# A change to a kernel

A Trainium2 kernel in Tile. Each change is traced through the code before it is run; then its result is given, and at the end why.

## The inputs

From the reference program:

~~~python
D_MODEL = 1024
BATCH = 1
SEQ = 2048
DEPTH = 1
DEC_BATCH = 8
DEC_SEQ = 1
PAST_LEN = 16384
PAGE_SIZE = 128
BRANCH_WIDTH = D_MODEL // 2
SSM_WIDTH = BRANCH_WIDTH
SSM_GROUP = 16
SSM_GROUPS = SSM_WIDTH // SSM_GROUP
SSM_STATE = 64
POOL_WIDTH = BRANCH_WIDTH
POOL_WINDOWS = (2, 4, 8, 16)
POOL_GROUPS = len(POOL_WINDOWS)
POOL_GROUP_WIDTH = POOL_WIDTH // POOL_GROUPS
POOL_HIST = max(POOL_WINDOWS) - 1
N_MEM = 256
MEM_HEADS = 4
MEM_HEAD_DIM = BRANCH_WIDTH // MEM_HEADS
MEM_WIDTH = MEM_HEADS * MEM_HEAD_DIM
N_BRANCH = 3
IN_WIDTH = SSM_WIDTH + POOL_WIDTH + MEM_WIDTH + N_BRANCH * D_MODEL
D_FF = -(-(8 * D_MODEL) // (3 * 256)) * 256
RMS_EPS = 1e-6
DT_MIN = 1e-3
DT_MAX = 1e-1
kernel_name = "hybrid_s5_pool_memxattn_step"
~~~

The reference program's inputs, by name, type and shape:

~~~text
x_prompt: float32 [1, 2048, 1024]
x_sample: float32 [8, 1, 1024]
mem_prompt: float32 [1, 256, 1024]
cache_mem_k: float32 [1, 8, 256, 4, 128]
cache_mem_v: float32 [1, 8, 256, 4, 128]
state_ssm_re: float32 [1, 8, 32, 64]
state_ssm_im: float32 [1, 8, 32, 64]
state_pool: float32 [1, 8, 15, 512]
g_mix_pre: float32 [1, 1024]
g_mix_post: float32 [1, 1024]
g_ffn_pre: float32 [1, 1024]
g_ffn_post: float32 [1, 1024]
g_mem: float32 [1, 1024]
w_in: float32 [1, 1024, 4608]
w_kv: float32 [1, 1024, 1024]
ssm_lam_re: float32 [1, 32, 64]
ssm_lam_im: float32 [1, 32, 64]
ssm_log_dt: float32 [1, 32]
ssm_b_re: float32 [1, 32, 64, 16]
ssm_b_im: float32 [1, 32, 64, 16]
ssm_c_re: float32 [1, 32, 16, 64]
ssm_c_im: float32 [1, 32, 16, 64]
ssm_d: float32 [1, 512]
ssm_w_glu: float32 [1, 512, 512]
ssm_b_glu: float32 [1, 512]
pool_w: float32 [1, 4, 128, 128]
pool_scale: float32 [1, 512]
w_branch_up: float32 [1, 3, 512, 1024]
w_out: float32 [1, 1024, 1024]
w_ffn_in: float32 [1, 1024, 5632]
w_ffn_out: float32 [1, 2816, 1024]
~~~

## The kernel

This version passes the check below. Parts that the changes do not touch are left out, as marked.

~~~python
import math
from contextlib import ExitStack
import numpy as np
import concourse.bass as bass
import concourse.bacc as bacc
import concourse.tile as tile
from concourse import mybir
from concourse.bass_utils import run_bass_kernel_spmd
from concourse.masks import make_identity
F32 = mybir.dt.float32
F32R = mybir.dt.float32r
I32 = mybir.dt.int32
# ... lines 13 to 15 left out
MUL, ADD, SUB = ALU.mult, ALU.add, ALU.subtract
P = 128
SEQ = 2048
DM = 1024
KD = DM // P
TQ = 512
NQ = SEQ // TQ
NCK = TQ // 4
NS = 8
QS = 1
BW = 512
NB = BW // P
DFF = 2816
NF = DFF // P
FCH = (6, 6, 5, 5)
FOFF = (0, 6, 12, 17)
NMEM = 256
NH = 4
W520 = TQ + NS
EPS = 1e-6
# ... lines 36 to 64 stand in the diff
        return NB * P
    if key[0] == "fo":
        return FCH[key[1]] * P
    return KD * P
def trunk(ctx, tc, nc, I, O):
    V, S, G, T = nc.vector, nc.scalar, nc.gpsimd, nc.tensor
    pool = ctx.enter_context(tc.tile_pool(name="sb", bufs=1))
# ... lines 72 to 79 stand in the diff
        return f"{tag}_{uid[0]}"
    def slot(tag, dt=F32):
        n = nm(tag)
        return pool.tile([P, SIZE.get(tag, W520)], dt, tag=tag, name=n, bufs=BUFS[tag])
    def small(shape, tag, bufs=1, dt=F32):
        n = nm(tag)
        return pool.tile(shape, dt, tag=tag, name=n, bufs=bufs)
    def psum():
        n = nm("pa")
        return psp.tile([P, 512], F32, tag="pa", name=n, bufs=6)
    def psum2():
        n = nm("pb")
        return psp.tile([P, 512], F32, tag="pb", name=n, bufs=2)
    def dram(shape, name):
        return drp.tile(shape, F32, tag=name, name=name, bufs=1)
    def f(ap):
        return ap.bitcast(F32)
    def split(dst_hi, dst_lo, src):
        S.activation(dst_hi, src, AF.Copy)
        V.tensor_tensor(dst_lo, src, f(dst_hi), SUB)
    def blocks(q):
        return [(0, 256), (256, 264)] if q == QS else [(0, 512)]
    def width(q):
        return W520 if q == QS else TQ
    ident = small([P, P], "ident")
    make_identity(nc, ident)
    ones = small([P, P], "ones")
# ... lines 107 to 109 left out
    g_pre, g_post, g_fpre, g_fpost, g_mem = (gv[:, i, :] for i in range(5))
# ... lines 111 to 117 left out
    carry = [small([P, 16], "carry_re"), small([P, 16], "carry_im")]
    for c in carry:
        V.memset(c, 0.0)
    d_kt = dram([P, NH * NMEM], "d_kt")
    d_v = dram([P, 2 * BW], "d_v")
    d_ops = dram([4, 7, P, 512], "d_ops")
# ... lines 124 to 132 stand in the diff
        n = _ncols(key)
        raw = slot("wr")
        if key[0] == "KT":
            src = d_kt
        elif key[0] == "V":
            src = d_v
        else:
            src = I["w_all"][_WIDX[key]]
        nc.sync.dma_start(raw[:, :n], src[:, :n])
        hi, lo = slot("wh", F32R), slot("wl", F32R)
        split(hi[:, :n], lo[:, :n], raw[:, :n])
        wstate["buf"][i] = (hi, lo)
    def wget(*key):
        i = wstate["cur"]
        assert seq[i] == key, (seq[i], key)
        while wstate["emit"] <= min(i + AHEAD, len(seq) - 1):
            w_emit(wstate["emit"])
            wstate["emit"] += 1
        wstate["cur"] += 1
        return wstate["buf"].pop(i)
    def mm3(out, wh, wl, rh, rl, start, stop):
        T.matmul(out, lhsT=wh, rhs=rh, start=start, stop=False)
        T.matmul(out, lhsT=wh, rhs=rl, start=False, stop=False)
        T.matmul(out, lhsT=wl, rhs=rh, start=False, stop=stop)
    def mmk(q, ps, w, act, off=0, first=True, last=True):
        hi, lo = w
        nk = len(act)
        bl = blocks(q)
        for k in range(nk):
            sl = slice(off + k * P, off + (k + 1) * P)
            st, sp = first and k == 0, last and k == nk - 1
            ah, al = act[k]
            for p_, (o, n) in zip(ps, bl):
                T.matmul(p_[:, :n], lhsT=hi[:, sl], rhs=ah[:, o:o + n], start=st, stop=False)
                T.matmul(p_[:, :n], lhsT=hi[:, sl], rhs=al[:, o:o + n], start=False, stop=False)
            for p_, (o, n) in zip(ps, bl):
                T.matmul(p_[:, :n], lhsT=lo[:, sl], rhs=ah[:, o:o + n], start=False, stop=sp)
    def pst(q):
# ... lines 171 to 196 stand in the diff
            xt = load_x(q, k)
            if k == 0:
                S.activation(st[:, :n], xt[:, :n], AF.Square)
            else:
# ... lines 201 to 209 stand in the diff
            V.scalar_tensor_tensor(t[:, :n], xt[:, :n], g_pre[:, k:k + 1], rb[:, :n], MUL, MUL)
# ... lines 211 to 217 stand in the diff
            nc.sync.dma_start(mt[i][:, :512], I["mem_t"][:, i, :])
        st, sq = slot("tmp"), slot("tmp")
        S.activation(st[:, :512], mt[0][:, :512], AF.Square)
        for i in range(1, 4):
            sq = slot("tmp")
# ... lines 223 to 225 left out
        rb = slot("rb")
# ... lines 227 to 250 left out
        for i in range(4):
            wh, wl = wget("wv", i)
# ... lines 253 to 260 left out
        for m in range(2):
            t = slot("tmp")
            S.activation(t[:, :BW], pv[m], AF.Copy)
# ... lines 264 to 270 stand in the diff
        V.scalar_tensor_tensor(r, k, -0.693359375, src, MUL, ADD)
        V.scalar_tensor_tensor(r, k, 2.12194440e-4, r, MUL, ADD)
        V.tensor_scalar(p, r, 1.0 / 5040.0, None, MUL)
        for c in (1.0 / 720, 1.0 / 120, 1.0 / 24, 1.0 / 6, 0.5, 1.0):
            V.scalar_tensor_tensor(p, p, c, r, ADD, MUL)
# ... lines 276 to 282 stand in the diff
        for bits in (5, 13, 21):
            c = math.floor(rest * 2.0 ** bits) / 2.0 ** bits
# ... lines 285 to 303 left out
    def s5_params():
        lam = small([P, 3, 16], "lam")
        nc.sync.dma_start(lam, I["lam"])
        lr, li, ld = (lam[:, i, :] for i in range(3))
# ... lines 308 to 314 stand in the diff
        V.tensor_tensor(th[:, 0, :], li, dt_, MUL)
        for m in range(1, 9):
            V.tensor_scalar(th[:, m, :], th[:, 0, :], float(2 ** m), None, MUL)
        mg = small([P, 2, 16], "mg")
# ... lines 319 to 354 left out
    def s5_operators(pre):
# ... lines 356 to 358 left out
        eye = small([P, 16], "eye")
        nc.sync.dma_start(eye, I["eye16"])
# ... lines 361 to 366 stand in the diff
            br_, bi_, cr_, ci_ = (pr[:, i] for i in range(4))
            wk = slot("tmp")
            wv = wk[:, :512].rearrange("p (w r c) -> p w r c", w=8, r=4)
            t0, t1, bbr, bbi = (wv[:, i] for i in range(4))
# ... lines 371 to 380 left out
            for k in range(1, 4):
                a_r, a_i = apow[k]
                V.tensor_tensor(t0, bbr, bc(a_r, g), MUL)
                V.tensor_tensor(t1, bbi, bc(a_i, g), MUL)
                V.tensor_tensor(Bv[0][:, :, 3 - k, :], t0, t1, SUB)
# ... lines 386 to 403 stand in the diff
            ps = psum2()
# ... lines 405 to 410 left out
            dg = kt[:, 64:128].rearrange("p (r c) -> p r c", r=4)
# ... lines 412 to 419 stand in the diff
                    n = 16 * (t + 1)
# ... lines 421 to 426 stand in the diff
                a_r, a_i = apow[t + 1]
                V.tensor_tensor(t0, cr_, bc(a_r, g), MUL)
                V.tensor_tensor(t1, ci_, bc(a_i, g), MUL)
                V.tensor_tensor(Wv[0][:, :, t, :], t0, t1, SUB)
                V.tensor_tensor(t0, cr_, bc(a_i, g), MUL)
                V.tensor_tensor(t1, ci_, bc(a_r, g), MUL)
# ... lines 433 to 447 stand in the diff
            S3 = ts_[:, :512].rearrange("p (r n) -> p r n", r=4)
            sl4 = slice(4 * g, 4 * g + 4)
            V.tensor_copy(C3[:, :, 0], cs[:, 2, sl4])
            V.tensor_copy(S3[:, :, 0], sn[:, 2, sl4])
            for j in range(7):
                n = 1 << j
                cb = cs[:, 2 + j, sl4].unsqueeze(2).to_broadcast([P, 4, n])
                sb_ = sn[:, 2 + j, sl4].unsqueeze(2).to_broadcast([P, 4, n])
# ... lines 456 to 469 stand in the diff
        for i in range(4):
            wh, wl = wget("us", i)
            for kk in range(2):
                k = 2 * i + kk
                sl = slice(kk * BW, (kk + 1) * BW)
                hi, lo = h[k]
                st, sp = k == 0, k == KD - 1
                outs = [(ps[s], slice(s * P, (s + 1) * P)) for s in range(4)]
                if pss is not None:
                    outs.append((pss[:NS, :], slice(TQ, W520)))
                for o, cs_ in outs:
                    T.matmul(o, lhsT=hi[:, cs_], rhs=wh[:, sl], start=st, stop=False)
                    T.matmul(o, lhsT=hi[:, cs_], rhs=wl[:, sl], start=False, stop=False)
                    T.matmul(o, lhsT=lo[:, cs_], rhs=wh[:, sl], start=False, stop=sp)
        U = [slot("U") for _ in range(4)]
        for s in range(4):
            for g in range(4):
                dst = U[g][:, :512].rearrange("p (x s c) -> p x s c", x=8, s=4)[:, :, s, :]
                src = ps[s][:, g * P:(g + 1) * P].rearrange("p (x c) -> p x c", x=8)
                if g % 2:
                    S.activation(dst, src, AF.Copy)
                else:
# ... lines 492 to 514 stand in the diff
            for i in range(4):
# ... lines 516 to 521 stand in the diff
        V.tensor_tensor(t0, Sn, e[1], MUL)
# ... lines 523 to 546 stand in the diff
        for i in range(4):
            sl = slice(i * P, (i + 1) * P)
# ... lines 549 to 572 stand in the diff
            uv = u[:NS, :512].rearrange("p (x s c) -> p x s c", x=8, s=4)
            G.memset(u[:NS, :512], 0.0)
            V.tensor_copy(uv[:, :, s, :], us[:, g * P:(g + 1) * P].rearrange("p (x c) -> p x c", x=8))
            pu = psum2()
# ... lines 577 to 581 left out
        h0 = small([P, 2, 4, NS], "h0", 1)
# ... lines 583 to 588 left out
        ev = pe[:, :8 * NS].rearrange("p (c r b) -> p c r b", c=2, r=4)
        hn = small([P, 2, 4, NS], "hn", 1)
        tt_ = small([P, 2, 4, NS], "hnt", 1)
        gs = slice(4 * g, 4 * g + 4)
# ... lines 593 to 596 left out
        V.tensor_tensor(hn[:, 0], hn[:, 0], ev[:, 0], ADD)
        V.tensor_tensor(hn[:, 1], h0[:, 1], a_r, MUL)
        V.tensor_tensor(tt_[:, 1], h0[:, 0], a_i, MUL)
# ... lines 600 to 623 stand in the diff
        for i in range(2):
            w = wget("gl", i)
            for mi in range(2):
                m = 2 * i + mi
                ps = pst(q)
                mmk(q, ps, w, act, off=mi * NB * P)
                t = slot("tmp")
                for p_, sl in each(q, ps):
                    S.activation(t[:, sl], p_, AF.Sigmoid, bias=bglu[:, m:m + 1])
                V.tensor_tensor(t[:, :n], t[:, :n], yT[m][:, :n], MUL)
                hi, lo = slot("br", F32R), slot("br", F32R)
                split(hi[:, :n], lo[:, :n], t[:, :n])
                out.append((hi, lo))
        return out
    def pool_project(q, m, h):
        n = width(q)
        w = wget("up", m)
        ps = pst(q)
        mmk(q, ps, w, h)
        pbt = slot("tmp")
        pb = pbt[:, :528].rearrange("p (s c) -> p s c", s=4)
        for i, (p_, (o, nn)) in enumerate(zip(ps, blocks(q))):
# ... lines 646 to 669 left out
        pd = slot("tmp")
        V.scalar_tensor_tensor(pd[:, :TQ].rearrange("p (s c) -> p s c", s=4), A[:, :, 4:132], 1.0 / win,
                               pb[:, :, 4:132], MUL, SUB)
        if q == QS:
# ... lines 674 to 676 left out
            nc.sync.dma_start(O["sp"][:, m], hs[:, :, 1:16])
            sm = small([P, NS], "sm", 2)
            V.tensor_reduce(sm, hs[:, :, 16 - win:16], AX, ADD)
            V.scalar_tensor_tensor(pd[:, TQ:W520], sm, 1.0 / win, hs[:, :, 15], MUL, SUB)
        hi, lo = slot("PT", F32R), slot("PT", F32R)
        split(hi[:, :n], lo[:, :n], pd[:, :n])
        return hi, lo
    def pool_mix(q, m, pd, w):
        ps = pst(q)
        mmk(q, ps, w, [pd], off=m * P)
        hi, lo = slot("br", F32R), slot("br", F32R)
        sc = pscale[:, m:m + 1]
        for p_, sl in each(q, ps):
            S.activation(hi[:, sl], p_, AF.Copy, scale=sc)
            V.scalar_tensor_tensor(lo[:, sl], p_, sc, f(hi[:, sl]), MUL, SUB)
        return hi, lo
    def q_project(q, m, h, qs):
        w = wget("uq", m)
        ps = pst(q)
        mmk(q, ps, w, h)
        hi, lo = slot("br", F32R), slot("br", F32R)
        for p_, sl in each(q, ps):
            e = min(sl.stop, TQ)
            nn = e - sl.start
            S.activation(hi[:, sl.start:e], p_[:, :nn], AF.Copy)
            V.tensor_tensor(lo[:, sl.start:e], p_[:, :nn], f(hi[:, sl.start:e]), SUB)
# ... lines 703 to 713 stand in the diff
                ts_ = slice((2 * half + j) * P, (2 * half + j + 1) * P)
                o = ps[:, j * NMEM:(j + 1) * NMEM]
                T.matmul(o, lhsT=hi[:, ts_], rhs=KT[0][:, ks], start=True, stop=False)
# ... lines 717 to 722 left out
            for j in range(2):
                sl = slice(j * NMEM, (j + 1) * NMEM)
                S.activation(e[:, sl], ps[:, sl], AF.Exp, bias=mx[:, j:j + 1], scale=SCALE, accum_out=mx[:, 2 + j:3 + j])
            V.reciprocal(mx[:, 4:6], mx[:, 2:4])
# ... lines 727 to 736 stand in the diff
        for mt in range(2):
            vs = slice(mt * BW + m * P, mt * BW + (m + 1) * P)
            mm3(po, Vw[0][:, vs], Vw[1][:, vs], pT[2 * mt][:, :TQ], pT[2 * mt + 1][:, :TQ], mt == 0, mt == 1)
# ... lines 740 to 746 stand in the diff
        S.activation(qrow, pt[:NH * NS, :P], AF.Copy)
        nc.sync.dma_start(d_qs, qrow)
        sc = small([P, 2, NS, NH], "sc")
        qv = d_qs.rearrange("(h b) d -> b h d", b=NS)
        for b in range(NS):
            qb = slot("xr")
            nc.sync.dma_start(qb[:, :512].rearrange("p (h d) -> p h d", h=NH),
                              qv[b].unsqueeze(0).to_broadcast([P, NH, P]))
            for mt in range(2):
                kc = slot("xr")
# ... lines 757 to 762 stand in the diff
        mx = small([NH * NS, 4], "smx")
        V.tensor_reduce(mx[:, 0:1], pp[:NH * NS, :NMEM], AX, ALU.max)
        V.tensor_scalar(mx[:, 0:1], mx[:, 0:1], -SCALE, None, MUL)
        e = small([NH * NS, NMEM], "se_s")
        S.activation(e, pp[:NH * NS, :NMEM], AF.Exp, bias=mx[:, 0:1], scale=SCALE, accum_out=mx[:, 1:2])
# ... lines 768 to 773 stand in the diff
            for hp in range(2):
                pb = slot("xr")
                nc.sync.dma_start(pb[:, :512].rearrange("p (h m) -> p h m", h=2),
                                  dv[b, 2 * hp:2 * hp + 2].unsqueeze(0).to_broadcast([P, 2, NMEM]))
                vc = slot("xr")
# ... lines 779 to 842 stand in the diff
        for m in range(KD):
            w = wget("wo", m)
            ps = pst(q)
            mmk(q, ps, w, mg)
# ... lines 847 to 886 stand in the diff
            wa = wget("fa", fi)
            pa = pst(q)
            mmk(q, pa, wa, h2)
# ... lines 890 to 905 stand in the diff
            mmk(q, ps, w, ft)
            if c == 0:
                z.append(slot("acc"))
            for p_, sl in each(q, ps):
                if c == 0:
# ... lines 911 to 952 stand in the diff
_OUTS = {
    "y_t": (NQ, P, KD, TQ), "ys_t": (P, KD, NS), "hp": (P, 2, 16), "pp": (P, NB, 4, 4),
    "mk": (P, NH, NMEM), "mv": (P, 2, BW), "hs": (P, 2, 16, NS), "sp": (P, NB, NS, 15),
# ... lines 956 to 1025 left out
def kernel(**inputs):
    arrays = _pack({k: np.asarray(v) for k, v in inputs.items()})
    nc = bacc.Bacc("TRN2", target_bir_lowering=False, num_devices=1)
    I = {k: nc.dram_tensor("in_" + k, v.shape, F32, kind="ExternalInput").ap() for k, v in arrays.items()}
# ... lines 1030 to 1037 left out
    pp = o["pp"].transpose(3, 2, 1, 0).reshape(16, BW)[1:].reshape(1, 1, 15, BW)
    mk = o["mk"].transpose(2, 1, 0).reshape(1, 1, NMEM, NH, P)
    mv = o["mv"].reshape(P, 2, NH, P).transpose(1, 0, 2, 3).reshape(1, 1, NMEM, NH, P)
    hs = [o["hs"][:, i].reshape(2, 64, 16, NS).transpose(3, 2, 0, 1).reshape(1, NS, 32, 64) for i in range(2)]
    sp = o["sp"].transpose(2, 3, 1, 0).reshape(1, NS, 15, BW)
    return tuple(np.ascontiguousarray(v) for v in (y, ys, hp[0], hp[1], pp, mk, mv, hs[0], hs[1], sp))
~~~

## The check

Each version is built for the chip and then run in the instruction-level simulator with its race detector on. The run must end, and the outputs must be finite and agree with the reference within bounds. A version can fail by a data race, a semaphore race, a deadlock, NaN or inf, wrong values, a read of memory that it has not written, or a refusal by the build. The simulator fills memory that was never written with NaN and refuses most reads of bytes that still belong to an earlier tile. Tile gives a tile its slot at its first write; tiles of one tag take their slots in the order in which the code first writes them, while other ready work may be reordered; a deadlock over slots is found when the kernel is built.

## Change 1, to the kernel above

~~~diff
--- before.py
+++ after.py
@@ -36,29 +36,44 @@
 SCALE = P ** -0.5
 GELU_K = 2.0 * math.sqrt(2.0 / math.pi)
 MAGIC = 1.5 * 2.0 ** 23
-AHEAD = 2
+AHEAD = 4
+ORDER = ((1, 2, 0), (0, 1, 2), (0, 1, 2), (0, 1, 2))
 def _weight_plan():
-    setup = [("wk", h) for h in range(NH)] + [("wv", i) for i in range(4)]
-    main = [("us", i) for i in range(4)]
-    main += [("up", m) for m in range(NB)]
-    main.insert(8, ("pw",))
-    main += [("uq", 0), ("KT",), ("V",)] + [("uq", m) for m in range(1, NH)]
-    main += [("gl", i) for i in range(2)]
-    for b in range(3):
+    us = [("us", i) for i in range(4)]
+    glu = [("gl", i) for i in range(2)]
+    proj = [("uq", 0), ("uq", 1), ("KT",), ("V",), ("uq", 2), ("uq", 3)]
+    proj += [("up", m) for m in range(NB)] + [("pw",)]
+    def gates(b):
+        r = []
         for j in range(KD):
             if j % 2 == 0:
-                main.append(("ub", b, j // 2))
-            main.append(("gt", b, j))
-    main += [("wo", m) for m in range(KD)]
+                r.append(("ub", b, j // 2))
+            r.append(("gt", b, j))
+        return r
+    wo = [("wo", m) for m in range(KD)]
+    ffn = []
     for c in range(len(FCH)):
         for f in range(FOFF[c], FOFF[c] + FCH[c]):
-            main += [("fa", f), ("fb", f)]
+            ffn += [("fa", f), ("fb", f)]
         if c > 0:
-            main += [("fo", c - 1, m) for m in range(KD)]
-    main += [("fo", len(FCH) - 1, m) for m in range(KD)]
-    return setup, main
-_SETUP, _MAIN = _weight_plan()
-_STORED = [k for k in _SETUP + _MAIN if k[0] not in ("KT", "V")]
+            ffn += [("fo", c - 1, m) for m in range(KD)]
+    ffn += [("fo", len(FCH) - 1, m) for m in range(KD)]
+    seq = [("wk", h) for h in range(NH)] + [("wv", i) for i in range(4)] + us
+    for q in range(NQ):
+        if q > 0:
+            seq += glu
+        seq += proj
+        for b in ORDER[q]:
+            if q == 0 and b == 0:
+                seq += glu
+            seq += gates(b)
+        seq += wo
+        if q + 1 < NQ:
+            seq += us
+        seq += ffn
+    return seq
+_SEQ = _weight_plan()
+_STORED = [k for k in dict.fromkeys(_SEQ) if k[0] not in ("KT", "V")]
 _WIDX = {k: i for i, k in enumerate(_STORED)}
 def _ncols(key):
     if key[0] == "pw":
@@ -72,8 +87,8 @@
     psp = ctx.enter_context(tc.tile_pool(name="ps", bufs=1, space=bass.MemoryType.PSUM))
     drp = ctx.enter_context(tc.tile_pool(name="dr", bufs=1, space=bass.MemoryType.DRAM))
     uid = [0]
-    BUFS = {"h": 16, "br": 24, "acc": 8, "xr": 4, "U": 6, "G": 4, "PT": 4, "tmp": 6, "rb": 1,
-            "ops": 7, "wr": 2, "wh": 3, "wl": 3}
+    BUFS = {"h": 16, "br": 24, "acc": 8, "xr": 3, "U": 7, "G": 2, "PT": 4, "tmp": 7, "rb": 1, "rb2": 1,
+            "ops": 4, "wr": 2, "wh": 4, "wl": 4}
     SIZE = {"tmp": 528, "ops": 512, "G": 512, "wr": 1024, "wh": 1024, "wl": 1024}
     def nm(tag):
         uid[0] += 1
@@ -124,9 +139,18 @@
     d_x2 = dram([NQ, KD, P, W520], "d_x2")
     d_qs = dram([NH * NS, P], "d_qs")
     d_ps = dram([NH * NS, NMEM], "d_ps")
-    seq = list(_SETUP)
-    for _ in range(NQ):
-        seq += _MAIN
+    d_rb = dram([NQ, P, W520], "d_rb")
+    background = []
+    def step(n=1):
+        while n > 0 and background:
+            try:
+                next(background[0])
+                n -= 1
+            except StopIteration:
+                background.pop(0)
+    def flush():
+        step(1 << 30)
+    seq = _SEQ
     wstate = {"emit": 0, "cur": 0, "buf": {}}
     def w_emit(i):
         key = seq[i]
@@ -171,26 +195,40 @@
         return [psum() for _ in blocks(q)]
     def each(q, ps):
         return [(p_[:, :n], slice(o, o + n)) for p_, (o, n) in zip(ps, blocks(q))]
+    def rsqrt_core(d, v, n):
+        a = slot("tmp")[:, :n]
+        V.tensor_scalar(d.bitcast(I32), v.bitcast(I32), -0.5, float(0x5F3759DF), MUL, ADD)
+        V.tensor_scalar(v, v, -0.5, None, MUL)
+        for _ in range(3):
+            V.tensor_tensor(a, d, d, MUL)
+            V.tensor_tensor(a, a, v, MUL)
+            V.scalar_tensor_tensor(d, a, 1.5, d, ADD, MUL)
     def rsqrt_mean(dst, sums, bl):
         for o, n in bl:
             ps = psum2()
             T.matmul(ps[:, :n], lhsT=ones, rhs=sums[:, o:o + n], start=True, stop=True)
-            v, a = slot("tmp")[:, :n], slot("tmp")[:, :n]
+            v = slot("tmp")[:, :n]
+            V.tensor_scalar(v, ps[:, :n], 1.0 / DM, EPS, MUL, ADD)
+            rsqrt_core(dst[:, o:o + n], v, n)
+    def rsqrt_scaled(dst, sums, r, bl):
+        for o, n in bl:
+            ps = psum2()
+            T.matmul(ps[:, :n], lhsT=ones, rhs=sums[:, o:o + n], start=True, stop=True)
+            v = slot("tmp")[:, :n]
             d = dst[:, o:o + n]
-            V.tensor_scalar(v, ps[:, :n], 1.0 / DM, EPS, MUL, ADD)
-            V.tensor_scalar(d.bitcast(I32), v.bitcast(I32), -0.5, float(0x5F3759DF), MUL, ADD)
-            V.tensor_scalar(v, v, -0.5, None, MUL)
-            for _ in range(3):
-                V.tensor_tensor(a, d, d, MUL)
-                V.tensor_tensor(a, a, v, MUL)
-                V.scalar_tensor_tensor(d, a, 1.5, d, ADD, MUL)
+            rr = r[:, o:o + n]
+            V.tensor_tensor(v, rr, ps[:, :n], MUL)
+            V.tensor_tensor(v, v, rr, MUL)
+            V.tensor_scalar(v, v, 1.0 / DM, EPS, MUL, ADD)
+            rsqrt_core(d, v, n)
+            V.tensor_tensor(d, d, rr, MUL)
     def load_x(q, k):
         t = slot("xr")
         nc.sync.dma_start(t[:, :TQ], I["x_t"][q, :, k, :])
         if q == QS:
             nc.sync.dma_start(t[:, TQ:], I["xs_t"][:, k, :])
         return t
-    def norm_x(q):
+    def norm_stats(q):
         n = width(q)
         st = slot("tmp")
         for k in range(KD):
@@ -201,9 +239,16 @@
                 sq = slot("tmp")
                 S.activation(sq[:, :n], xt[:, :n], AF.Square)
                 G.tensor_tensor(st[:, :n], st[:, :n], sq[:, :n], ADD)
+            if k % 2:
+                yield
         rb = slot("rb")
         rsqrt_mean(rb, st, blocks(q))
-        h = []
+        nc.sync.dma_start(d_rb[q, :, :n], rb[:, :n])
+        yield
+    def norm_apply(q, h):
+        n = width(q)
+        rb = slot("rb")
+        nc.sync.dma_start(rb[:, :n], d_rb[q, :, :n])
         for k in range(KD):
             xt = load_x(q, k)
             t = slot("tmp")
@@ -211,7 +256,7 @@
             hi, lo = slot("h", F32R), slot("h", F32R)
             split(hi[:, :n], lo[:, :n], t[:, :n])
             h.append((hi, lo))
-        return h
+            yield
     def mem_kv():
         mt = [slot("br") for _ in range(4)]
         for i in range(4):
@@ -264,7 +309,7 @@
             nc.sync.dma_start(d_v[:, m * BW:(m + 1) * BW], t[:, :BW])
             nc.sync.dma_start(O["mv"][:, m, :], t[:, :BW])
     def exp_precise(dst, src, n):
-        k, r, p = (small([P, 144], "se", 3)[:, :n] for _ in range(3))
+        k, r, p = (slot("tmp")[:, :n] for _ in range(3))
         V.tensor_scalar(k, src, 1.0 / math.log(2.0), MAGIC, MUL, ADD)
         V.tensor_scalar(k, k, -MAGIC, None, ADD)
         V.tensor_scalar(k, k, -126.0, 127.0, ALU.max, ALU.min)
@@ -276,7 +321,7 @@
         V.tensor_scalar(k.bitcast(I32), k, float(2 ** 23), float(127 * 2 ** 23), MUL, ADD)
         V.scalar_tensor_tensor(dst, p, 1.0, k, ADD, MUL)
     def sincos(sn, cs, th, n):
-        k, h2, p = (small([P, 144], "se", 3)[:, :n] for _ in range(3))
+        k, h2, p = (slot("tmp")[:, :n] for _ in range(3))
         V.tensor_scalar(k, th, 1.0 / (2.0 * math.pi), MAGIC, MUL, ADD)
         V.tensor_scalar(k, k, -MAGIC, None, ADD)
         rest = 2.0 * math.pi
@@ -308,7 +353,7 @@
         w = small([P, 12, 16], "s5w")
         dt_, mag, den, fr, fi, t0, t1, zr = (w[:, i, :] for i in range(8))
         exp_precise(dt_, ld, 16)
-        th = small([P, 9, 16], "th")
+        th = slot("tmp")[:, :144].rearrange("p (a b) -> p a b", a=9)
         ex = small([P, 2, 16], "ex")
         V.tensor_tensor(ex[:, 0, :], lr, dt_, MUL)
         V.tensor_scalar(ex[:, 1, :], ex[:, 0, :], 4.0, None, MUL)
@@ -361,6 +406,7 @@
         def bc(a, g):
             return a[:, 4 * g:4 * g + 4].unsqueeze(2).to_broadcast([P, 4, 16])
         for g in range(4):
+            yield
             bt = slot("tmp")
             nc.sync.dma_start(bt[:, :256], I["bc_s5"][:, g, :])
             pr = bt[:, :256].rearrange("p (w r c) -> p w r c", w=4, r=4)
@@ -386,18 +432,19 @@
                 V.tensor_tensor(t0, bbi, bc(a_r, g), MUL)
                 V.tensor_tensor(t1, bbr, bc(a_i, g), MUL)
                 V.tensor_tensor(Bv[1][:, :, 3 - k, :], t0, t1, ADD)
-            BD = [slot("acc"), slot("acc")]
+            yield
+            BD = [slot("br"), slot("br")]
             for c in range(2):
                 bd = BD[c][:, :512].rearrange("p (r h s c) -> p r h (s c)", r=4, h=2, s=4)
-                V.memset(BD[c][:, :512], 0.0)
+                G.memset(BD[c][:, :512], 0.0)
                 bsrc = Bc[c][:, :256].rearrange("p (r x) -> p r x", r=4)
                 for h in range(2):
                     sl = slice(64 * h, 64 * h + 64)
-                    V.tensor_copy(bd[sl, :, h, :], bsrc[sl])
+                    S.activation(bd[sl, :, h, :], bsrc[sl], AF.Copy)
                 ps = psum2()
                 for i in range(4):
                     T.transpose(ps[:, i * P:(i + 1) * P], BD[c][:, i * P:(i + 1) * P], ident)
-                ev = slot("acc")
+                ev = slot("br")
                 S.activation(ev[:, :512], ps, AF.Copy)
                 nc.sync.dma_start(d_ops[g, c], ev[:, :512])
             V.tensor_scalar(t1, ci_, -1.0, None, MUL)
@@ -412,8 +459,8 @@
             V.tensor_tensor(dg, dpp[:, 4 * g:4 * g + 4].unsqueeze(2).to_broadcast([P, 4, 16]),
                             eye.unsqueeze(1).to_broadcast([P, 4, 16]), MUL)
             V.tensor_tensor(ktv, dg, ps[:, :64].rearrange("p (r c) -> p r c", r=4), ADD)
-            tp = slot("acc")
-            V.memset(tp[:, :512], 0.0)
+            tp = slot("br")
+            G.memset(tp[:, :512], 0.0)
             tpv = tp[:, :512].rearrange("p (r t h c) -> p r h t c", r=4, h=2, t=4)
             for h in range(2):
                 for t in range(4):
@@ -421,6 +468,7 @@
                     src = 64 * h + 16 * (3 - t)
                     nc.sync.dma_start(tpv[64 * h:64 * h + n, :, h, t, :], ktv[src:src + n])
             nc.sync.dma_start(d_ops[g, 2], tp[:, :512])
+            yield
             Wc = [slot("tmp"), slot("tmp")]
             Wv = [t[:, :256].rearrange("p (r s c) -> p r s c", r=4, s=4) for t in Wc]
             for t in range(4):
@@ -433,15 +481,16 @@
                 V.tensor_tensor(t0, t0, t1, ADD)
                 V.tensor_scalar(Wv[1][:, :, t, :], t0, -1.0, None, MUL)
             for c in range(2):
-                wd = slot("acc")
-                V.memset(wd[:, :512], 0.0)
+                wd = slot("br")
+                G.memset(wd[:, :512], 0.0)
                 wdv = wd[:, :512].rearrange("p (r t h c) -> p r h t c", r=4, h=2, t=4)
                 wsrc = Wc[c][:, :256].rearrange("p (r t c) -> p r t c", r=4, t=4)
                 for h in range(2):
                     sl = slice(64 * h, 64 * h + 64)
-                    V.tensor_copy(wdv[sl, :, h, :], wsrc[sl])
+                    S.activation(wdv[sl, :, h], wsrc[sl], AF.Copy)
                 nc.sync.dma_start(d_ops[g, 3 + c], wd[:, :512])
-            tc_, ts_ = slot("acc"), slot("acc")
+            yield
+            tc_, ts_ = slot("br"), slot("br")
             u0 = slot("tmp")
             u1 = slot("tmp")
             C3 = tc_[:, :512].rearrange("p (r n) -> p r n", r=4)
@@ -456,14 +505,15 @@
                 a0 = u0[:, :4 * n].rearrange("p (r n) -> p r n", r=4)
                 a1 = u1[:, :4 * n].rearrange("p (r n) -> p r n", r=4)
                 cl, sl_ = C3[:, :, 0:n], S3[:, :, 0:n]
-                V.tensor_tensor(a0, cl, cb, MUL)
-                V.tensor_tensor(a1, sl_, sb_, MUL)
-                V.tensor_tensor(C3[:, :, n:2 * n], a0, a1, SUB)
-                V.tensor_tensor(a0, sl_, cb, MUL)
-                V.tensor_tensor(a1, cl, sb_, MUL)
-                V.tensor_tensor(S3[:, :, n:2 * n], a0, a1, ADD)
+                G.tensor_tensor(a0, cl, cb, MUL)
+                G.tensor_tensor(a1, sl_, sb_, MUL)
+                G.tensor_tensor(C3[:, :, n:2 * n], a0, a1, SUB)
+                G.tensor_tensor(a0, sl_, cb, MUL)
+                G.tensor_tensor(a1, cl, sb_, MUL)
+                G.tensor_tensor(S3[:, :, n:2 * n], a0, a1, ADD)
             nc.sync.dma_start(d_ops[g, 5], tc_[:, :512])
             nc.sync.dma_start(d_ops[g, 6], ts_[:, :512])
+            yield "done"
     def ssm_project(q, h):
         ps = [psum() for _ in range(4)]
         pss = psum2() if q == QS else None
@@ -492,23 +542,21 @@
                     V.tensor_copy(dst, src)
         us = None
         if pss is not None:
-            us = small([NS, BW], "us")
+            us = slot("U")[:NS, :BW]
             S.activation(us, pss[:NS, :], AF.Copy)
         return U, us
-    def s5_group(q, g, U, us):
-        ops = []
-        for i in range(7):
+    def s5_group(q, g, U, us, out):
+        def op(i):
             t = slot("ops")
             nc.sync.dma_start(t, d_ops[g, i])
-            ops.append(t)
-        Bre, Bim, Tp, Wre, Wim, Cs, Sn = ops
+            return t
+        Bre, Bim = op(0), op(1)
         pu = psum2()
         for i in range(4):
             T.transpose(pu[:, i * P:(i + 1) * P], U[:, i * P:(i + 1) * P], ident)
         Ut = slot("U")
         S.activation(Ut[:, :512], pu, AF.Copy)
-        Gr, Gi = slot("G"), slot("G")
-        gr, gi = Gr[:, :512], Gi[:, :512]
+        yield
         e = []
         for B in (Bre, Bim):
             pe = psum2()
@@ -516,6 +564,11 @@
                 sl = slice(i * P, (i + 1) * P)
                 T.matmul(pe[:, sl], lhsT=B[:, sl], rhs=Ut[:, sl], start=True, stop=True)
             e.append(pe)
+        if q == QS:
+            samp = sample_state(g, us, Bre, Bim)
+        Cs, Sn = op(5), op(6)
+        Gr, Gi = slot("G"), slot("G")
+        gr, gi = Gr[:, :512], Gi[:, :512]
         t0, t1 = slot("tmp")[:, :512], slot("tmp")[:, :512]
         V.tensor_tensor(gr, Cs, e[0], MUL)
         V.tensor_tensor(t1, Sn, e[0], MUL)
@@ -523,24 +576,28 @@
         V.tensor_tensor(gi, Cs, e[1], MUL)
         G.tensor_tensor(gr, gr, t0, ADD)
         G.tensor_tensor(gi, gi, t1, SUB)
+        yield
         for i in range(4):
             r = 4 * g + i
             sl = slice(i * P, (i + 1) * P)
             dec = r4[:, r:r + 1].to_broadcast([P, P])
             V.tensor_tensor_scan(gr[:, sl], dec, gr[:, sl], carry[0][:, r:r + 1], MUL, ADD)
             V.tensor_tensor_scan(gi[:, sl], dec, gi[:, sl], carry[1][:, r:r + 1], MUL, ADD)
+        yield
         t2, t3 = slot("tmp")[:, :512], slot("tmp")[:, :512]
         t0, t1 = slot("tmp")[:, :512], slot("tmp")[:, :512]
         V.tensor_tensor(t0, gr, Cs, MUL)
         V.tensor_tensor(t1, gi, Sn, MUL)
         V.tensor_tensor(t2, gr, Sn, MUL)
         V.tensor_tensor(t3, gi, Cs, MUL)
+        yield
         v3 = lambda a: a.rearrange("p (r n) -> p r n", r=4)
         gs = slice(4 * g, 4 * g + 4)
-        for dst, a, b, op, cy in ((gr, t0, t1, SUB, carry[0]), (gi, t2, t3, ADD, carry[1])):
+        for dst, a, b, o, cy in ((gr, t0, t1, SUB, carry[0]), (gi, t2, t3, ADD, carry[1])):
             V.tensor_copy(v3(dst)[:, :, 0], cy[:, gs])
-            V.tensor_tensor(v3(dst)[:, :, 1:P], v3(a)[:, :, 0:P - 1], v3(b)[:, :, 0:P - 1], op)
-            V.tensor_tensor(cy[:, gs], v3(a)[:, :, P - 1], v3(b)[:, :, P - 1], op)
+            V.tensor_tensor(v3(dst)[:, :, 1:P], v3(a)[:, :, 0:P - 1], v3(b)[:, :, 0:P - 1], o)
+            V.tensor_tensor(cy[:, gs], v3(a)[:, :, P - 1], v3(b)[:, :, P - 1], o)
+        Tp, Wre, Wim = op(2), op(3), op(4)
         py = psum2()
         pyv = py.rearrange("p (t r x) -> p r t x", t=4, r=4)
         t3d = lambda a: a.rearrange("p (t x) -> p t x", t=4)
@@ -549,24 +606,31 @@
             T.matmul(pyv[:, i], lhsT=Ut[:, sl], rhs=t3d(Tp[:, sl]), start=True, stop=False)
             T.matmul(pyv[:, i], lhsT=gr[:, sl], rhs=t3d(Wre[:, sl]), start=False, stop=False)
             T.matmul(pyv[:, i], lhsT=gi[:, sl], rhs=t3d(Wim[:, sl]), start=False, stop=True)
-        def gelu(dst, src):
-            S.activation(dst, src, AF.Square)
-            V.tensor_scalar(dst, dst, 0.044715, 1.0, MUL, ADD)
-            V.tensor_tensor(dst, dst, src, MUL)
-            S.activation(dst, dst, AF.Sigmoid, scale=GELU_K)
-            V.tensor_tensor(dst, dst, src, MUL)
+        yield
         y = slot("tmp")[:, :512]
         gelu(y, py)
+        if q == QS:
+            ysT = sample_out(g, samp, Tp, Wre, Wim)
+        yield
         pt = psum2()
         for t in range(4):
             T.transpose(pt[:, t * P:(t + 1) * P], y[:, t * P:(t + 1) * P], ident)
         yT = slot("U")
         S.activation(yT[:, :TQ], pt, AF.Copy)
         if q == QS:
-            s5_sample(g, us, ops, yT, gelu)
-        return yT
-    def s5_sample(g, us, ops, yT, gelu):
-        Bre, Bim, Tp, Wre, Wim, Cs, Sn = ops
+            V.tensor_copy(yT[:, TQ:W520], ysT)
+        out.append(yT)
+        yield
+    def s5(q, U, us, out):
+        for g in range(4):
+            yield from s5_group(q, g, U[g], us, out)
+    def gelu(dst, src):
+        S.activation(dst, src, AF.Square)
+        V.tensor_scalar(dst, dst, 0.044715, 1.0, MUL, ADD)
+        V.tensor_tensor(dst, dst, src, MUL)
+        S.activation(dst, dst, AF.Sigmoid, scale=GELU_K)
+        V.tensor_tensor(dst, dst, src, MUL)
+    def sample_state(g, us, Bre, Bim):
         ut = []
         for s in (0, 3):
             u = slot("tmp")
@@ -600,24 +664,28 @@
         V.tensor_tensor(hn[:, 1], hn[:, 1], tt_[:, 1], ADD)
         V.tensor_tensor(hn[:, 1], hn[:, 1], ev[:, 1], ADD)
         nc.sync.dma_start(O["hs"][:, :, 4 * g:4 * g + 4, :], hn)
+        return ut[0], h0
+    def sample_out(g, samp, Tp, Wre, Wim):
+        ut, h0 = samp
         py = psum2()
         for i in range(4):
             sl = slice(i * 32, (i + 1) * 32)
-            def first(w):
-                return w[:, i * P:i * P + 32]
-            T.matmul(py[:NS, sl], lhsT=ut[0][:, i, :], rhs=first(Tp), start=True, stop=False)
-            T.matmul(py[:NS, sl], lhsT=h0[:, 0, i, :], rhs=first(Wre), start=False, stop=False)
-            T.matmul(py[:NS, sl], lhsT=h0[:, 1, i, :], rhs=first(Wim), start=False, stop=True)
+            t0 = slice(i * P, i * P + 32)
+            T.matmul(py[:NS, sl], lhsT=ut[:, i, :], rhs=Tp[:, t0], start=True, stop=False)
+            T.matmul(py[:NS, sl], lhsT=h0[:, 0, i, :], rhs=Wre[:, t0], start=False, stop=False)
+            T.matmul(py[:NS, sl], lhsT=h0[:, 1, i, :], rhs=Wim[:, t0], start=False, stop=True)
         ys = small([NS, P], "ys", 1)
         gelu(ys, py[:NS, :P])
         pt = psum2()
         T.transpose(pt[:, :NS], ys, ident[:NS, :NS])
-        V.tensor_copy(yT[:, TQ:W520], pt[:, :NS])
+        ysT = small([P, NS], "ysT", 1)
+        V.tensor_copy(ysT, pt[:, :NS])
+        return ysT
     def glu(q, yT):
         n = width(q)
         act = []
         for m in range(NB):
-            hi, lo = slot("acc", F32R), slot("acc", F32R)
+            hi, lo = slot("br", F32R), slot("br", F32R)
             split(hi[:, :n], lo[:, :n], yT[m][:, :n])
             act.append((hi, lo))
         out = []
@@ -703,11 +771,10 @@
         if q == QS:
             V.tensor_copy(qs[:, m, :], ps[-1][:, 256:264])
         return hi, lo
-    def attend(q, m, qt, KT, Vw, os_):
+    def scores(q, m, qt, KT):
         hi, lo = qt
         ks = slice(m * NMEM, (m + 1) * NMEM)
-        pT = [slot("PT", F32R) for _ in range(4)]
-        pp = [psum2() for _ in range(2)]
+        es = []
         for half in range(2):
             ps = psum()
             for j in range(2):
@@ -727,10 +794,17 @@
             for j in range(2):
                 sl = slice(j * NMEM, (j + 1) * NMEM)
                 V.tensor_scalar(e[:, sl], e[:, sl], mx[:, 4 + j:5 + j], None, MUL)
+            es.append(e)
+        return es
+    def attend(q, m, es, Vw):
+        pp = [psum2() for _ in range(2)]
+        for half in range(2):
             for j in range(2):
                 s = 2 * half + j
                 for mt in range(2):
-                    T.transpose(pp[mt][:, s * P:(s + 1) * P], e[:, j * NMEM + mt * P:j * NMEM + (mt + 1) * P], ident)
+                    T.transpose(pp[mt][:, s * P:(s + 1) * P],
+                                es[half][:, j * NMEM + mt * P:j * NMEM + (mt + 1) * P], ident)
+        pT = [slot("PT", F32R) for _ in range(4)]
         for mt in range(2):
             split(pT[2 * mt][:, :TQ], pT[2 * mt + 1][:, :TQ], pp[mt])
         po = psum()
@@ -740,7 +814,7 @@
         oh, ol = slot("br", F32R), slot("br", F32R)
         split(oh[:, :TQ], ol[:, :TQ], po)
         return oh, ol
-    def sample_attention(qs):
+    def sample_attention(qs, o_mem):
         pt = psum2()
         T.transpose(pt[:NH * NS, :P], qs.rearrange("p h b -> p (h b)"), ident)
         qrow = small([NH * NS, P], "qrow")
@@ -757,6 +831,7 @@
                 nc.sync.dma_start(kc[:, :512], I["ck"][b, mt])
                 G.tensor_tensor(kc[:, :512], kc[:, :512], qb[:, :512], MUL)
                 V.tensor_reduce(sc[:, mt, b, :], kc[:, :512].rearrange("p (h d) -> p h d", h=NH), AX, ADD)
+                yield
         pp = psum2()
         for mt in range(2):
             T.transpose(pp[:NH * NS, mt * P:(mt + 1) * P], sc[:, mt].rearrange("p b h -> p (b h)"), ident)
@@ -768,6 +843,7 @@
         V.reciprocal(mx[:, 2:3], mx[:, 1:2])
         V.tensor_scalar(e, e, mx[:, 2:3], None, MUL)
         nc.sync.dma_start(d_ps, e)
+        yield
         os_ = small([P, NS, NH], "os")
         dv = d_ps.rearrange("(b h) m -> b h m", b=NS)
         for b in range(NS):
@@ -779,64 +855,68 @@
                 nc.sync.dma_start(vc[:, :512], I["cv_t"][:, b, hp])
                 G.tensor_tensor(vc[:, :512], vc[:, :512], pb[:, :512], MUL)
                 V.tensor_reduce(os_[:, b, 2 * hp:2 * hp + 2], vc[:, :512].rearrange("p (h m) -> p h m", h=2), AX, ADD)
-        return os_
-    def branches(q, h):
-        U, us = ssm_project(q, h)
-        if q == 0:
-            s5_operators(s5_params())
-        yT, pds = [], []
-        for i in range(4):
-            yT.append(s5_group(q, i, U[i], us))
-        pool_pd = []
-        o_pool = []
-        for m in range(NB):
-            pool_pd.append(pool_project(q, m, h))
+                yield
+        for m in range(NH):
+            hi, lo = o_mem[m]
+            split(hi[:, TQ:W520], lo[:, TQ:W520], os_[:, :, m])
+        yield
+    def projections(q, h, br):
+        qs = small([P, NH, NS], "qs") if q == QS else None
+        o_mem, pd, es, qt = [], [], {}, []
+        qt.append(q_project(q, 0, h, qs))
+        step()
+        qt.append(q_project(q, 1, h, qs))
+        KT = wget("KT")
+        es[0] = scores(q, 0, qt[0], KT)
+        Vw = wget("V")
+        step()
+        qt.append(q_project(q, 2, h, qs))
+        o_mem.append(attend(q, 0, es[0], Vw))
+        es[1] = scores(q, 1, qt[1], KT)
+        step()
+        qt.append(q_project(q, 3, h, qs))
+        o_mem.append(attend(q, 1, es[1], Vw))
+        es[2] = scores(q, 2, qt[2], KT)
+        step()
+        pd.append(pool_project(q, 0, h))
+        o_mem.append(attend(q, 2, es[2], Vw))
+        es[3] = scores(q, 3, qt[3], KT)
+        step()
+        pd.append(pool_project(q, 1, h))
+        o_mem.append(attend(q, 3, es[3], Vw))
+        step()
+        for m in (2, 3):
+            pd.append(pool_project(q, m, h))
+            step()
         w = wget("pw")
-        for m in range(NB):
-            o_pool.append(pool_mix(q, m, pool_pd[m], w))
-        qs = small([P, NH, NS], "qs") if q == QS else None
-        o_mem = []
-        qt = [q_project(q, 0, h, qs)]
-        KT = wget("KT")
-        Vw = wget("V")
-        for m in range(NH):
-            if m > 0:
-                qt.append(q_project(q, m, h, qs))
-            o_mem.append(attend(q, m, qt[m], KT, Vw, None))
+        br[1] = [pool_mix(q, m, pd[m], w) for m in range(NB)]
+        br[2] = o_mem
         if q == QS:
-            os_ = sample_attention(qs)
-            for m in range(NH):
-                hi, lo = o_mem[m]
-                split(hi[:, TQ:W520], lo[:, TQ:W520], os_[:, :, m])
-        o_ssm = glu(q, yT)
-        return [o_ssm, o_pool, o_mem]
-    def merge(q, h, br):
+            background.append(sample_attention(qs, o_mem))
+    def gates(q, b, first, last, h, ob, acc, out):
         n = width(q)
-        acc = [None] * KD
-        out = []
-        for b in range(3):
-            wub = None
-            for j in range(KD):
-                if j % 2 == 0:
-                    wub = wget("ub", b, j // 2)
-                wg = wget("gt", b, j)
-                pg = pst(q)
-                mmk(q, pg, wg, h)
-                pu = pst(q)
-                mmk(q, pu, wub, br[b], off=(j % 2) * NB * P)
-                if b == 0:
-                    acc[j] = slot("acc")
-                t = slot("tmp")
-                for (g_, sl), (u_, _) in zip(each(q, pg), each(q, pu)):
-                    S.activation(t[:, sl], g_, AF.Sigmoid)
-                    V.tensor_tensor(acc[j][:, sl] if b == 0 else t[:, sl], t[:, sl], u_, MUL)
-                if b > 0:
-                    (G if b == 1 else V).tensor_tensor(acc[j][:, :n], acc[j][:, :n], t[:, :n], ADD)
-                if b == 2:
-                    hi, lo = slot("br", F32R), slot("br", F32R)
-                    split(hi[:, :n], lo[:, :n], acc[j][:, :n])
-                    out.append((hi, lo))
-        return out
+        wub = None
+        for j in range(KD):
+            if j % 2 == 0:
+                wub = wget("ub", b, j // 2)
+            wg = wget("gt", b, j)
+            pg = pst(q)
+            mmk(q, pg, wg, h)
+            pu = pst(q)
+            mmk(q, pu, wub, ob, off=(j % 2) * NB * P)
+            if first:
+                acc.append(slot("acc"))
+            t = acc[j] if first else slot("tmp")
+            for (g_, sl), (u_, _) in zip(each(q, pg), each(q, pu)):
+                S.activation(t[:, sl], g_, AF.Sigmoid)
+                V.tensor_tensor(t[:, sl], t[:, sl], u_, MUL)
+            if not first:
+                (V if last else G).tensor_tensor(acc[j][:, :n], acc[j][:, :n], t[:, :n], ADD)
+            if last:
+                hi, lo = slot("br", F32R), slot("br", F32R)
+                split(hi[:, :n], lo[:, :n], acc[j][:, :n])
+                out.append((hi, lo))
+            step()
     def out_project(q, mg):
         n = width(q)
         z, st = [], slot("tmp")
@@ -847,40 +927,38 @@
             zt = slot("acc")
             sq = st if m == 0 else slot("tmp")
             for p_, sl in each(q, ps):
-                V.tensor_copy(zt[:, sl], p_)
                 S.activation(sq[:, sl], p_, AF.Square)
+                S.activation(zt[:, sl], p_, AF.Copy, scale=g_post[:, m:m + 1])
             if m > 0:
                 V.tensor_tensor(st[:, :n], st[:, :n], sq[:, :n], ADD)
             z.append(zt)
+            step()
         return z, st
     def residual(q, z, st):
         n = width(q)
         rb = slot("rb")
         rsqrt_mean(rb, st, blocks(q))
         st2 = slot("tmp")
+        h2 = []
         for k in range(KD):
             xt = load_x(q, k)
-            t = slot("tmp")
-            V.tensor_tensor(t[:, :n], z[k][:, :n], rb[:, :n], MUL)
-            V.scalar_tensor_tensor(z[k][:, :n], t[:, :n], g_post[:, k:k + 1], xt[:, :n], MUL, ADD)
-            nc.sync.dma_start(d_x2[q, k, :, :n], z[k][:, :n])
-            if k == 0:
-                S.activation(st2[:, :n], z[k][:, :n], AF.Square)
-            else:
-                sq = slot("tmp")
-                S.activation(sq[:, :n], z[k][:, :n], AF.Square)
-                V.tensor_tensor(st2[:, :n], st2[:, :n], sq[:, :n], ADD)
-        rb2 = slot("rb")
+            zk = z[k][:, :n]
+            V.tensor_tensor(zk, zk, rb[:, :n], MUL)
+            V.tensor_tensor(zk, zk, xt[:, :n], ADD)
+            nc.sync.dma_start(d_x2[q, k, :, :n], zk)
+            hi, lo = slot("h", F32R), slot("h", F32R)
+            gk = g_fpre[:, k:k + 1]
+            S.activation(hi[:, :n], zk, AF.Copy, scale=gk)
+            V.scalar_tensor_tensor(lo[:, :n], zk, gk, f(hi[:, :n]), MUL, SUB)
+            h2.append((hi, lo))
+            sq = st2 if k == 0 else slot("tmp")
+            S.activation(sq[:, :n], zk, AF.Square)
+            if k > 0:
+                G.tensor_tensor(st2[:, :n], st2[:, :n], sq[:, :n], ADD)
+        rb2 = slot("rb2")
         rsqrt_mean(rb2, st2, blocks(q))
-        h2 = []
-        for k in range(KD):
-            t = slot("tmp")
-            V.scalar_tensor_tensor(t[:, :n], z[k][:, :n], g_fpre[:, k:k + 1], rb2[:, :n], MUL, MUL)
-            hi, lo = slot("h", F32R), slot("h", F32R)
-            split(hi[:, :n], lo[:, :n], t[:, :n])
-            h2.append((hi, lo))
-        return h2
-    def ffn_in(q, c, h2):
+        return h2, rb2
+    def ffn_in(q, c, h2, rb2):
         n = width(q)
         out = []
         for fi in range(FOFF[c], FOFF[c] + FCH[c]):
@@ -890,16 +968,21 @@
             wb = wget("fb", fi)
             pb = pst(q)
             mmk(q, pb, wb, h2)
-            t = slot("tmp")
-            for (a_, sl), (b_, _) in zip(each(q, pa), each(q, pb)):
-                S.activation(t[:, sl], a_, AF.Sigmoid)
-                V.tensor_tensor(t[:, sl], t[:, sl], a_, MUL)
+            t, sg = slot("tmp"), slot("tmp")
+            for a_, sl in each(q, pa):
+                V.tensor_tensor(t[:, sl], rb2[:, sl], a_, MUL)
+            S.activation(sg[:, :n], t[:, :n], AF.Sigmoid)
+            G.tensor_tensor(t[:, :n], t[:, :n], sg[:, :n], MUL)
+            for b_, sl in each(q, pb):
                 V.tensor_tensor(t[:, sl], t[:, sl], b_, MUL)
             hi, lo = slot("br", F32R), slot("br", F32R)
             split(hi[:, :n], lo[:, :n], t[:, :n])
             out.append((hi, lo))
+            step()
         return out
-    def ffn_out(q, c, ft, z):
+    def ffn_out(q, c, ft, z, last):
+        n = width(q)
+        st = slot("tmp") if last else None
         for m in range(KD):
             w = wget("fo", c, m)
             ps = pst(q)
@@ -911,42 +994,90 @@
                     S.activation(z[m][:, sl], p_, AF.Copy)
                 else:
                     V.tensor_tensor(z[m][:, sl], z[m][:, sl], p_, ADD)
-    def finish(q, z):
+            if last:
+                sq = st if m == 0 else slot("tmp")
+                S.activation(sq[:, :n], z[m][:, :n], AF.Square)
+                if m > 0:
+                    V.tensor_tensor(st[:, :n], st[:, :n], sq[:, :n], ADD)
+            if m % 2:
+                step()
+        return st
+    def finish(q, z, st, rb2):
         n = width(q)
-        st = slot("tmp")
-        for k in range(KD):
-            sq = st if k == 0 else slot("tmp")
-            S.activation(sq[:, :n], z[k][:, :n], AF.Square)
-            if k > 0:
-                G.tensor_tensor(st[:, :n], st[:, :n], sq[:, :n], ADD)
         rb = slot("rb")
-        rsqrt_mean(rb, st, blocks(q))
+        rsqrt_scaled(rb, st, rb2, blocks(q))
+        yield
         for k in range(KD):
             xt = slot("xr")
             nc.sync.dma_start(xt[:, :n], d_x2[q, k, :, :n])
-            t = slot("tmp")
-            V.tensor_tensor(t[:, :n], z[k][:, :n], rb[:, :n], MUL)
-            V.scalar_tensor_tensor(z[k][:, :n], t[:, :n], g_fpost[:, k:k + 1], xt[:, :n], MUL, ADD)
+            zk = z[k][:, :n]
+            V.scalar_tensor_tensor(zk, zk, g_fpost[:, k:k + 1], rb[:, :n], MUL, MUL)
+            V.tensor_tensor(zk, zk, xt[:, :n], ADD)
             nc.sync.dma_start(O["y_t"][q, :, k, :], z[k][:, :TQ])
             if q == QS:
                 nc.sync.dma_start(O["ys_t"][:, k, :], z[k][:, TQ:W520])
+            yield
+    def run(*gens):
+        for gen in gens:
+            for _ in gen:
+                pass
+    def s5_first(U, yT):
+        pre = s5_params()
+        yield
+        ops = s5_operators(pre)
+        for g in range(4):
+            for mark in ops:
+                yield
+                if mark == "done":
+                    break
+            yield from s5_group(0, g, U[g], None, yT)
     mem_kv()
-    h = norm_x(0)
+    run(norm_stats(0))
+    h = []
+    run(norm_apply(0, h))
+    yT = []
+    U, us = ssm_project(0, h)
+    background.append(s5_first(U, yT))
     for q in range(NQ):
-        br = branches(q, h)
-        mg = merge(q, h, br)
+        br = [None] * 3
+        if q > 0:
+            br[0] = glu(q, yT)
+        projections(q, h, br)
+        acc, mg = [], []
+        for i, b in enumerate(ORDER[q]):
+            if b == 0 and q == 0:
+                flush()
+                br[0] = glu(q, yT)
+            if b == 2 and q == QS:
+                flush()
+            if i == 1 and q + 1 < NQ:
+                background.append(norm_stats(q + 1))
+            gates(q, b, i == 0, i == 2, h, br[b], acc, mg)
+        flush()
+        h = []
+        if q + 1 < NQ:
+            background.append(norm_apply(q + 1, h))
         z, st = out_project(q, mg)
-        h2 = residual(q, z, st)
+        flush()
+        h2, rb2 = residual(q, z, st)
+        if q + 1 < NQ:
+            U, us = ssm_project(q + 1, h)
+            yT = []
+            background.append(s5(q + 1, U, us, yT))
         z = []
-        prev = ffn_in(q, 0, h2)
+        prev = ffn_in(q, 0, h2, rb2)
         for c in range(1, len(FCH)):
-            cur = ffn_in(q, c, h2)
-            ffn_out(q, c - 1, prev, z)
+            cur = ffn_in(q, c, h2, rb2)
+            ffn_out(q, c - 1, prev, z, False)
             prev = cur
+        flush()
         if q + 1 < NQ:
-            h = norm_x(q + 1)
-        ffn_out(q, len(FCH) - 1, prev, z)
-        finish(q, z)
+            h = []
+            background.append(norm_apply(q + 1, h))
+        st = ffn_out(q, len(FCH) - 1, prev, z, True)
+        flush()
+        background.append(finish(q, z, st, rb2))
+    flush()
     nc.sync.dma_start(O["hp"][:, 0, :], carry[0])
     nc.sync.dma_start(O["hp"][:, 1, :], carry[1])
     nc.sync.dma_start(O["pp"], hist)
~~~

### Trace

1. Hunks, in order.
- `AHEAD` 2→4; new `ORDER`; one weight list `_SEQ` for all q.
- `BUFS`: xr 4→3, U 6→7, G 4→2, tmp 6→7, new rb2 1, ops 7→4, wh/wl 3→4; PT stays 4, pa 6, pb 2.
- New DRAM `d_rb`; `background`, `step`, `flush`.
- `rsqrt_core`, `rsqrt_scaled` (tmp, pb); `norm_x` split into `norm_stats` and `norm_apply` (rb, xr, h, `d_rb`).
- `exp_precise`, `sincos`, `th` move to tmp.
- `s5_operators`: yields, acc→br, memsets and rotation products to GpSimd, copies to ScalarE.
- `us` moves to U; `s5_group` becomes a generator with later ops loads; `sample_state`, `sample_out`, `ysT`.
- `glu` act acc→br.
- `attend` split into `scores` and `attend` (pb, PT, pa, br); `sample_attention` yields.
- `projections` interleaves `q_project`, `scores`, `attend`, `pool_project`; `gates` replaces `merge`.
- `out_project`, `residual`, `ffn_in`, `ffn_out`, `finish`: gains and rb2 moved.
- Main loop rewritten.

2. Does `assert seq[i] == key` hold? For q=0 the calls are wk, wv, us0-3, uq0, uq1, KT, V, uq2, uq3, up0-3, pw, gates 1, gates 2, gl0-1, gates 0, wo, us, ffn. `_SEQ` lists the same. For q=1..3 `glu` comes first in both, and `us` is dropped at q=3 in both. The assert never fires.

3. Does SBUF fit? Bytes per partition for the `BUFS` tags after the change: h 33280, br 49920, acc 16640, xr 6240, U 14560, G 4096, PT 8320, tmp 14784, rb+rb2 4160, ops 8192, wr 8192, wh+wl 32768; sum 201152. Before: 199008. That is +2144. Removed smalls are se 1728, th 576 and us 2048; `ysT` adds 32. Net change is −2176 bytes, below the version that built.

4. Are the new operands legal? The GpSimd additions touch br, tmp, st2 and acc tiles and the small tiles `cs` and `sn`, all in SBUF, so the PSUM ban is not met. `V.tensor_tensor(v, rr, ps[:, :n], MUL)` and `V.tensor_tensor(t[:, sl], rb2[:, sl], a_, MUL)` each take one PSUM input, the limit that the Trainium skill's "PSUM — Partial Sum Buffer" gives for a VectorE instruction. `wdv[sl, :, h]` is [64,4,4,16], matching `wsrc[sl]`, with partitions from dim 0 only. On how many free dims an activation accepts, the Trainium skill does not say; a small refusal risk stays there.

5. Does `AHEAD = 4` over 4 wh slots block by itself? `wget` of index i emits up to i+4, five tiles. The fifth waits for a slot while the matmuls reading tile i are other ready work and can go first. KT and V are held long, which leaves two slots for uq2, uq3, up0, up1 in turn; each is released by its own projection. Prefetch depth alone forms no cycle.

6. PT through `projections`, q=0, four slots. Writers: `pT = [slot("PT", F32R) for _ in range(4)]` in `attend`, and `hi, lo = slot("PT", F32R), slot("PT", F32R)` in `pool_project`. Order of first writes:
- attend 0: 4 tiles, read by `mm3(po, ...)`, released.
- attend 1: 4 tiles, released likewise.
- pd[0]: 2 tiles, last read in `pool_mix` by `mmk(q, ps, w, [pd], off=m * P)`.
- attend 2: two slots free. pT[0], pT[1] are written, the mt=0 `mm3` reads them, and pT[2], pT[3] take the freed slots. This completes.
- pd[1]: 2 tiles. PT now holds pd[0] hi, lo and pd[1] hi, lo: 4 of 4.
- attend 3: `split(pT[0], pT[1], pp[0])` needs a slot.

7. Who can free one? Only the matmuls of `pool_mix(q, 0, ...)` or `pool_mix(q, 1, ...)`. Their first instruction is the first write of `ps = pst(q)`, a pa tile. The code writes pa tiles in this order: pool_project 1, `po = psum()` of attend 3, pool_project 2, pool_project 3, pool_mix 0. Tiles of one tag are first written in code order, so pool_mix 0 stands behind `po`. The first write of `po` is `T.matmul(out, lhsT=wh, rhs=rh, start=start, stop=False)` with `rh = pT[0][:, :TQ]`. The cycle is: pT[0] waits for a pd release, that release waits for the pool_mix `ps`, that `ps` waits for `po`, and `po` waits for pT[0]. Reordering cannot break it, and the background generator uses no PT tile.

8. A count to resolve: the passing code also created 8 PT tiles (four `pool_pd`) on 4 slots before any `pool_mix`. There the pa tiles ahead of pool_mix 0 were the `pool_project` outputs, written from `h` and weights with no PT input. So pool_mix 0 could run and free pd[0] for pd[2]. `attend` came only after all mixes. The new order puts a PT-dependent pa tile in front of the last readers of `pd[0]` and `pd[1]`, which is the difference.

9. Could something stall or fail earlier? Before attend 3 the background has run five steps: params, the top yield, bt/wk/Bc, BD/kt/tp, Wc/wd. The tags of `Bc`, `kt` and the scores' `e` lie in left-out lines, so the tmp count cannot be formed. Any shortage there would also be a slot cycle at build.

10. h, 16 slots. `norm_apply(q+1)` fills all 16 during `out_project`, and `residual` then asks for 16 more before `ssm_project(q+1, h)` in code. `ssm_project` needs pa, us weights and, at q+1=1, a pb tile behind the `rb2` statistic. That statistic needs the squares of `zk`, not the h2 writes. It can run first and free h, so this one closes through reordering.

11. br, 24 slots. For q≥1: glu out 8, o_mem 8, pool 8 makes 24, with qt freed by `scores`. The last gate needs 16 for out plus 8 for its branch. The FFN needs 12+12. Each peak fits exactly.

12. ops, U, acc. Bre, Bim, Cs, Sn fill 4 ops slots and have their last reads before op(2..4) need slots. U stays within its 7 slots: U0-3 and us take 5, and U[g] is freed by its transposes before Ut is written. `finish` has emitted k=0..6 after eight steps, so acc[0] of the next gate finds z[0] free.

13. First reads and values. `d_rb[q, :, :n]` is stored by `norm_stats(q+1)`, flushed before `norm_apply(q+1)` loads the same n columns. `o_mem` columns 512:520 are split in `sample_attention`, flushed at `b == 2 and q == QS`. In `ffn_in`, rb2 scales branch a but not b, so z lacks one rb2. `rsqrt_scaled` forms rr²·sum/DM+eps and multiplies d by rr, which restores it.

14. Weighing. The PT/pa cycle of steps 6-7 rests on printed lines, arises at q=0 and holds on every schedule. It should be found at build, before any race or value could show. A refusal of the ScalarE copy in step 4 is only possible. The forecast is a slot deadlock at attend 3 of q=0.

Verdict before the run: it deadlocks (chance of passing: 3 in 100).

### Result

The version deadlocked.

~~~text
DeadlockException: Deadlock detected!
Tile h0_1047_5393 (needed by I-5394, InstDMACopy from kernel.py::647) is waiting for a slot of tag 'h0' of pool 'sb' (bufs=1); all of that tag's slots are held by h0_926_4734.
Tile hs_1628_8472 (needed by I-8473, InstDMACopy from kernel.py::743) is waiting for a slot of tag 'hs' of pool 'sb' (bufs=1); all of that tag's slots are held by hs_1599_8326.
Tile xr_624_3276 (needed by I-3277, InstDMACopy from kernel.py::227) is waiting for a slot of tag 'xr' of pool 'sb' (bufs=3); all of that tag's slots are held by xr_619_3260, xr_620_3264, xr_622_3270.
Tile wh_283_1323 (needed by I-1325, InstActivation from kernel.py::113) is waiting for a slot of tag 'wh' of pool 'sb' (bufs=4); all of that tag's slots are held by wh_150_621, wh_200_906, wh_225_1033, wh_255_1177.
Tile pb_318_1502 (needed by I-1503, InstMatmult from kernel.py::556) is waiting for a slot of tag 'pb' of pool 'ps' (bufs=2); all of that tag's slots are held by pb_292_1369, pb_293_1370.
Tile wr_320_1509 (needed by I-1510, InstDMACopy from kernel.py::165) is waiting for a slot of tag 'wr' of pool 'sb' (bufs=2); all of that tag's slots are held by wr_282_1321, wr_305_1448.
Tile PT_294_1379 (needed by I-1383, InstActivation from kernel.py::113) is waiting for a slot of tag 'PT' of pool 'sb' (bufs=4); all of that tag's slots are held by PT_261_1216, PT_262_1217, PT_290_1365, PT_291_1366.
If the tiles on a line above must be live at the same time, raise bufs= for their tag or give some of them another tag.
  line 1162, in kernel: with tile.TileContext(nc) as tc, ExitStack() as ctx:
~~~

## Trying a fix

Steps 6 and 7 found it. `PT_294_1379` is `pT[0]` of attend 3; `PT_261_1216`, `PT_262_1217`, `PT_290_1365` and `PT_291_1366` are `pd[0]` and `pd[1]`. A repair has to put attend 3's `po` ahead of every `pd`; moving two calls does so without more memory.

~~~diff
--- before.py
+++ after.py
@@ -879,10 +879,10 @@
         es[2] = scores(q, 2, qt[2], KT)
         step()
-        pd.append(pool_project(q, 0, h))
         o_mem.append(attend(q, 2, es[2], Vw))
         es[3] = scores(q, 3, qt[3], KT)
         step()
+        o_mem.append(attend(q, 3, es[3], Vw))
+        pd.append(pool_project(q, 0, h))
         pd.append(pool_project(q, 1, h))
-        o_mem.append(attend(q, 3, es[3], Vw))
         step()
         for m in (2, 3):
~~~

All four attends now release their PT tiles before `pd[0]`. `pd[2]` and `pd[3]` still wait for mixes, but the pa tiles ahead of pool_mix 0 then need only `h` and weights. At q=1 the projections 2 and 3 and mix 0 take six pa tiles, exactly the count. Weight order and the eight `step()` calls stay. Later tmp or br cycles, or wrong values, could have been hidden; that is the main remaining risk. Chance of passing: 70 in 100.

The patched version passed the check.

The run confirms that the build finds no slot cycle and that the outputs agree; the patched version was not run on a chip. The patch cures the fault for the check. It gives up the interleaving of `pool_project` 0 and 1 with attends 2 and 3. "has to put attend 3's `po` ahead of every `pd`" is too strong: step 6 shows an attend completing beside one pd pair. Moving `pool_project` 0 was not tested alone.

## Why change 1 failed

The deciding rule comes from the check's statement on Tile: tiles of one tag are first written in code order. The message names no `pa` tile, so the link through `po` is read from the code. The waits of the other tags likely queue behind the cycle. The passing kernel had the same `PT` lines, but in each q it ran every `pool_mix` before any `attend`, so no `po` of that q stood in front of them.

On a chip. The build stops while the instructions are being ordered, so no program exists and nothing reaches a chip.

The trace in hindsight. Steps 6 and 7 decided it and hold. The sums of step 3 recount to 201152, 199008 and −2176. Step 4 goes too far in its remark on free dims: the Trainium skill's "SBUF — State Buffer" describes an operand as one start address with step and count pairs in a 4-D tensor layout, and the copy of `wsrc[sl]` has three free dims.

Step 9 rested on left-out tags (`Bc`, `kt`, `e`), as did the claim in step 7 that the background uses no `PT` tile; the message lists no `tmp` wait. The trace named no second fault, and the run showed none. The patched version keeps the ScalarE copy of step 4, `AHEAD = 4` of step 5 and the `h` order of step 10, so those doubts close for the build and the simulator; the chip is not run.

To carry over. When a change interleaves two stages that share a pool tag, count the tiles held for a later reader against `bufs`. Then check whether that reader's own output tile stands, in its tag's code order, behind a write that needs the full tag.
